# Query high-half rounding on the Pool engine in the attention phase, with the staging buffer it reads

A Trainium2 kernel in raw Bass, reviewed for correctness before it was run.

## The reference

~~~python
import jax, jax.numpy as jnp
from jax import lax
import numpy as np
D_MODEL = 1024
BATCH = 1
SEQ = 512
DEPTH = 2
N_A = DEPTH // 2
N_B = DEPTH - N_A
M_HEADS = 4
M_QK = D_MODEL // (2 * M_HEADS)
M_V = D_MODEL // M_HEADS
M_CHUNK = 64
GATE_CAP = 15.0
M_IN = 2 * M_HEADS * M_QK + 2 * D_MODEL + 2 * M_HEADS
F_HEADS = 16
F_HD = D_MODEL // F_HEADS
Q_BLOCK = 128
KV_OUT = 2 * D_MODEL + F_HEADS
D_FF = ((-(-8 * D_MODEL // 3) + 255) // 256) * 256
EPS = 1e-6
kernel_name = "yoco_mlstm_fox_hybrid"
def rmsnorm(x, g):
    xf = x.astype(jnp.float32)
    y = xf * lax.rsqrt(jnp.mean(xf * xf, axis=-1, keepdims=True) + EPS)
    return (y * g.astype(jnp.float32)).astype(x.dtype)
def softcap(a, cap):
    return cap * jnp.tanh(a / cap)
def mlstm_chunkwise(q, k, v, ig, lf):
    B, H, S, dk = q.shape
    dv = v.shape[-1]
    L = M_CHUNK
    nc = S // L
    q = q * dk ** -0.5
    def to_chunks(a):
        return jnp.moveaxis(a.reshape(B, H, nc, L, *a.shape[3:]), 2, 0)
    qc, kc, vc, ic, fc = (to_chunks(a) for a in (q, k, v, ig, lf))
    causal = jnp.tril(jnp.ones((L, L), dtype=bool))
    def step(carry, inp):
        C, n, m = carry
        qb, kb, vb, ib, fb = inp
        b = jnp.cumsum(fb, axis=-1)
        dmat = jnp.where(causal, b[..., :, None] - b[..., None, :] + ib[..., None, :], -jnp.inf)
        inter = b + m[..., None]
        m_t = jnp.maximum(inter, jnp.max(dmat, axis=-1))
        w = jnp.exp(dmat - m_t[..., None])
        a = jnp.exp(inter - m_t)
        s = jnp.einsum('bhtd,bhsd->bhts', qb, kb) * w
        num = a[..., None] * jnp.einsum('bhtd,bhde->bhte', qb, C) + jnp.einsum('bhts,bhse->bhte', s, vb)
        den = a * jnp.einsum('bhtd,bhd->bht', qb, n) + jnp.sum(s, axis=-1)
        h = num / jnp.maximum(jnp.abs(den), jnp.exp(-m_t))[..., None]
        bl = b[..., -1]
        ws = bl[..., None] - b + ib
        m_new = jnp.maximum(bl + m, jnp.max(ws, axis=-1))
        a_c = jnp.exp(bl + m - m_new)
        ws = jnp.exp(ws - m_new[..., None])
        C = a_c[..., None, None] * C + jnp.einsum('bhs,bhsd,bhse->bhde', ws, kb, vb)
        n = a_c[..., None] * n + jnp.einsum('bhs,bhsd->bhd', ws, kb)
        return (C, n, m_new), h
    init = (jnp.zeros((B, H, dk, dv), jnp.float32), jnp.zeros((B, H, dk), jnp.float32),
            jnp.zeros((B, H), jnp.float32))
    _, h = lax.scan(step, init, (qc, kc, vc, ic, fc))
    return jnp.moveaxis(h, 0, 2).reshape(B, H, S, dv)
def mlstm_mixer(h, w_in, gate_b, hn_g, w_out):
    B, S, _ = h.shape
    dq = M_HEADS * M_QK
    proj = h @ w_in
    q, k, v, o, gi, gf = jnp.split(
        proj, [dq, 2 * dq, 2 * dq + D_MODEL, 2 * dq + 2 * D_MODEL, 2 * dq + 2 * D_MODEL + M_HEADS], axis=-1)
    heads = lambda a, d: a.reshape(B, S, M_HEADS, d).transpose(0, 2, 1, 3).astype(jnp.float32)
    q, k, v = heads(q, M_QK), heads(k, M_QK), heads(v, M_V)
    ig = softcap((gi + gate_b[:M_HEADS]).astype(jnp.float32), GATE_CAP).transpose(0, 2, 1)
    lf = jax.nn.log_sigmoid(softcap((gf + gate_b[M_HEADS:]).astype(jnp.float32), GATE_CAP)).transpose(0, 2, 1)
    hh = mlstm_chunkwise(q, k, v, ig, lf)
    hh = hh * lax.rsqrt(jnp.mean(hh * hh, axis=-1, keepdims=True) + EPS)
    hh = hh.transpose(0, 2, 1, 3).reshape(B, S, D_MODEL) * hn_g.astype(jnp.float32)
    y = jax.nn.sigmoid(o.astype(jnp.float32)) * hh
    return y.astype(h.dtype) @ w_out
def shared_kv(x, cs, g, mod_w, mod_b, w, f_b):
    B, S, _ = x.shape
    sh, sc = jnp.split((cs @ mod_w + mod_b)[:, None, :], 2, axis=-1)
    h = rmsnorm(x, g) * (1 + sc) + sh
    p = h @ w
    k, v, fg = jnp.split(p, [D_MODEL, 2 * D_MODEL], axis=-1)
    heads = lambda a: a.reshape(B, S, F_HEADS, F_HD).transpose(0, 2, 1, 3)
    logf = jax.nn.log_sigmoid((fg + f_b).astype(jnp.float32))
    F = jnp.cumsum(logf, axis=1).transpose(0, 2, 1)
    return heads(k), heads(v), F
def fox_attention(q, k, v, F):
    S = q.shape[2]
    scale = F_HD ** -0.5
    outs = []
    for i in range(S // Q_BLOCK):
        q0, q1 = i * Q_BLOCK, (i + 1) * Q_BLOCK
        qb, kb, vb = q[:, :, q0:q1], k[:, :, :q1], v[:, :, :q1]
        logits = (jnp.einsum('bhqd,bhkd->bhqk', qb, kb).astype(jnp.float32) * scale
                  + F[:, :, q0:q1, None] - F[:, :, None, :q1])
        mask = (q0 + jnp.arange(Q_BLOCK))[:, None] >= jnp.arange(q1)[None, :]
        p = jax.nn.softmax(jnp.where(mask, logits, -jnp.inf), axis=-1).astype(vb.dtype)
        outs.append(jnp.einsum('bhqk,bhkd->bhqd', p, vb))
    return jnp.concatenate(outs, axis=2)
def fox_mixer(h, k, v, F, w_q, w_out):
    B, S, _ = h.shape
    q = (h @ w_q).reshape(B, S, F_HEADS, F_HD).transpose(0, 2, 1, 3)
    o = fox_attention(q, k, v, F)
    return o.transpose(0, 2, 1, 3).reshape(B, S, D_MODEL) @ w_out
def swiglu(h, w_in, w_out):
    g, u = jnp.split(h @ w_in, 2, axis=-1)
    return (jax.nn.silu(g) * u) @ w_out
def setup_inputs(seed: int = 0) -> dict:
    key = jax.random.key(seed)
    ks = iter(jax.random.split(key, 32))
    D = D_MODEL
    nrm = lambda shape, s: jax.random.normal(next(ks), shape, jnp.float32) * s
    return {
        "x": nrm((BATCH, SEQ, D), 1.0),
        "c": nrm((BATCH, D), 1.0),
        "mod_w": nrm((DEPTH, D, 6 * D), D ** -0.5),
        "mod_b": nrm((DEPTH, 6 * D), 0.02),
        "mix_pre_g": 1.0 + nrm((DEPTH, D), 0.02),
        "mix_post_g": 1.0 + nrm((DEPTH, D), 0.02),
        "ffn_pre_g": 1.0 + nrm((DEPTH, D), 0.02),
        "ffn_post_g": 1.0 + nrm((DEPTH, D), 0.02),
        "ffn_w_in": nrm((DEPTH, D, 2 * D_FF), D ** -0.5),
        "ffn_w_out": nrm((DEPTH, D_FF, D), D_FF ** -0.5),
        "a_w_in": nrm((N_A, D, M_IN), D ** -0.5),
        "a_gate_b": nrm((N_A, 2 * M_HEADS), 0.02),
        "a_hnorm_g": 1.0 + nrm((N_A, D), 0.02),
        "a_w_out": nrm((N_A, D, D), D ** -0.5),
        "kv_norm_g": 1.0 + nrm((D,), 0.02),
        "kv_mod_w": nrm((D, 2 * D), D ** -0.5),
        "kv_mod_b": nrm((2 * D,), 0.02),
        "kv_w": nrm((D, KV_OUT), D ** -0.5),
        "kv_fgate_b": nrm((F_HEADS,), 0.02),
        "b_w_q": nrm((N_B, D, D), D ** -0.5),
        "b_w_out": nrm((N_B, D, D), D ** -0.5),
    }
def reference(x, c, mod_w, mod_b, mix_pre_g, mix_post_g, ffn_pre_g, ffn_post_g, ffn_w_in, ffn_w_out,
              a_w_in, a_gate_b, a_hnorm_g, a_w_out, kv_norm_g, kv_mod_w, kv_mod_b, kv_w, kv_fgate_b,
              b_w_q, b_w_out):
    cs = jax.nn.silu(c)
    k_sh = v_sh = F_sh = None
    for l in range(DEPTH):
        sh1, sc1, g1, sh2, sc2, g2 = jnp.split((cs @ mod_w[l] + mod_b[l])[:, None, :], 6, axis=-1)
        h = rmsnorm(x, mix_pre_g[l]) * (1 + sc1) + sh1
        if l < N_A:
            y = mlstm_mixer(h, a_w_in[l], a_gate_b[l], a_hnorm_g[l], a_w_out[l])
        else:
            if l == N_A:
                k_sh, v_sh, F_sh = shared_kv(x, cs, kv_norm_g, kv_mod_w, kv_mod_b, kv_w, kv_fgate_b)
            y = fox_mixer(h, k_sh, v_sh, F_sh, b_w_q[l - N_A], b_w_out[l - N_A])
        x = x + g1 * rmsnorm(y, mix_post_g[l])
        h = rmsnorm(x, ffn_pre_g[l]) * (1 + sc2) + sh2
        x = x + g2 * rmsnorm(swiglu(h, ffn_w_in[l], ffn_w_out[l]), ffn_post_g[l])
    return x
_drawn_inputs = setup_inputs
def setup_inputs(seed=0):
    import zlib
    import numpy as np
    out = dict(_drawn_inputs(seed))
    spreads = {}
    factors = {'mix_post_g': 3.698,
     'ffn_pre_g': 3.455,
     'ffn_post_g': 4.344,
     'a_gate_b': 8.0,
     'a_hnorm_g': 4.951,
     'kv_norm_g': 6.351,
     'kv_mod_b': 5.334,
     'kv_fgate_b': 22.258}
    for name, (base, spread) in spreads.items():
        noise = np.random.default_rng([zlib.crc32(name.encode()), seed]).standard_normal(out[name].shape)
        drawn = base * np.exp(spread * noise) if base else spread * noise
        out[name] = __import__('jax').numpy.asarray(drawn.astype(out[name].dtype))
    for name, factor in factors.items():
        out[name] = (out[name] * factor).astype(out[name].dtype)
    return out
~~~

## The kernel before

This version passed the check below.

Parts that the change does not touch are left out, as marked.

~~~python
from contextlib import ExitStack
import numpy as np
import concourse.bass as bass
from concourse import mybir
F32 = mybir.dt.float32
F32R = mybir.dt.float32r
BF16 = mybir.dt.bfloat16
ALU = mybir.AluOpType
ACT = mybir.ActivationFunctionType
AX_X = mybir.AxisListType.X
ds = bass.ds
P = 128
D = 1024
S = 512
KT = D // P
TT = S // P
HALF = 512
MH = 4
DK = D // (2 * MH)
DV = D // MH
FH = 16
HD = D // FH
PAIRS = FH // 2
FF = 2816
FT = FF // P
CAP = 15.0
EPS = 1e-6
WBIG = 2 * D
WSMALL = D
MIXBLK = 16
BIG = MIXBLK + FT
PERL = BIG + FT
UNITS = 14
NEG = -1.0e30
FREE = 1
(SH1_0, SC1_0, G1_0, SH2_0, SC2_0, G2_0, KVSH, KVSC, SH1_1, SC1_1, G1_1, SH2_1, SC2_1, G2_1) = range(UNITS)
ACC = 5
GAINS = ["mix0", "ffn0", "kv", "mix1", "ffn1", "hn", "c"]
CB = UNITS * KT
COL = {n: CB + i * KT for i, n in enumerate(GAINS)}
CMG = CB + len(GAINS) * KT
CFG = CMG + 1
NCOL = CFG + 1
# ... lines 44 to 59 left out
def build(nc, x_in, wbig, wsmall, mods, cols, rows, gw0, gw1, out):
    ctx = ExitStack()
    with ctx:
        def sb(name, shape, dt=F32):
            return ctx.enter_context(nc.sbuf_tensor(name, shape, dt))
        sems = {}
        def sem(name):
            if name not in sems:
                sems[name] = ctx.enter_context(nc.semaphore(name))
# ... lines 69 to 93 left out
        trib = sb("trib", [P, 2, P], BF16)
        epsc = sb("epsc", [P, 1])
        gwr = sb("gwr", [P, KT, 36])
        gwh = sb("gwh", [P, KT, 36], F32R)
        gwl = sb("gwl", [P, KT, 36], F32R)
        hb = sb("hb", [P, 2, HALF])
        xt = [xn[:], hb[:].rearrange("p a n -> p (a n)")]
        a0 = (nc.sbuf_base + 31) // 32 * 32
        room = nc.sbuf_usable_end - a0
        def place(tag, want):
            at, got = a0, {}
            for name, shape, dt in want:
                size = int(np.prod(shape[1:])) * (2 if dt == BF16 else 4)
                got[name] = nc.alloc_sbuf_tensor_at(f"{tag}_{name}", shape, dt, offset=at)
                at += (size + 31) // 32 * 32
            assert at - a0 <= room, (tag, at - a0, room)
            return got
        A = place("a", [("qk", [P, 8, S], F32), ("v", [P, TT, MH, DV + 1], F32), ("og", [P, TT, D], F32),
                        ("sT", [P, TT, S], F32), ("Mp", [P, S], F32R), ("gc", [P, TT, 36], F32)])
        acc_at = m_at + 2 * D * 4
        A["wT"] = acc[:, 0, :].rearrange("p (a n) -> p a n", a=2)
        A["kst"], A["w4"] = acc[:, 1, 0:S], acc[:, 1, S:2 * S]
        A["Mh"] = nc.alloc_sbuf_tensor_at("a_Mh", [P, S], F32R, offset=acc_at + (D + S) * 4)
        off = a0 + (8 * S + TT * MH * (DV + 1) + TT * D) * 4
        G = {}
        for i, name in enumerate(["th", "L", "nB", "G2"]):
            G[name] = nc.alloc_sbuf_tensor_at(f"g_{name}", [P, S], F32, offset=off + i * S * 4)
        B = place("b", [("k", [P, PAIRS, S], F32), ("v", [P, TT, D], F32), ("q", [P, PAIRS, S], F32),
                        ("PT", [P, TT, S], F32), ("nF", [P, S], F32R)])
        B["qhi"] = nc.alloc_sbuf_tensor_at("b_qhi", [P, 2, S], F32R, offset=m_at)
        B["qlo"] = nc.alloc_sbuf_tensor_at("b_qlo", [P, 2, S], F32R, offset=m_at + D * 4)
        B["nFm"] = nc.alloc_sbuf_tensor_at("b_nFm", [P, 2, S], F32R, offset=acc_at + 4 * D * 4)
        B["Pm"] = brow[:].rearrange("p a (b n) -> p (a b) n", b=2)
        B["vst"] = xn[:, 0:TT * P].rearrange("p (a n) -> p a n", a=TT)
        offb = a0 + (PAIRS * S + TT * D + PAIRS * S) * 4
        GB = {}
        for i, name in enumerate(["a", "mn", "L", "F"]):
            GB[name] = nc.alloc_sbuf_tensor_at(f"gb_{name}", [P, S], F32, offset=offb + i * S * 4)
        F = place("f", [("act", [P, FT, S], F32), ("sg", [P, 2, S], F32), ("ahi", [P, 2, S], F32R),
                        ("alo", [P, 2, S], F32R)])
        ps = ctx.enter_context(nc.psum_tensor("ps", [P, 8, HALF], F32))
        w_in = [sem("w_in0"), sem("w_in1")]
        whi_ok = [sem("whi_ok0"), sem("whi_ok1")]
        wlo_ok = [sem("wlo_ok0"), sem("wlo_ok1")]
        w_used = [sem("w_used0"), sem("w_used1")]
        m_in = [sem("m_in0"), sem("m_in1")]
        m_used = [sem("m_used0"), sem("m_used1")]
        acc_ok = sem("acc_ok")
        consts_in, rows_in, x_in_ok = sem("consts_in"), sem("rows_in"), sem("x_in_ok")
        setup_pool, setup_dve = sem("setup_pool"), sem("setup_dve")
        block = ctx.enter_context(nc.Block())
        @block.sync
        def _(sp):
            sp.dma_start(ct[:], cols).then_inc(consts_in, 16)
            for one in whi_ok + wlo_ok + w_used:
                sp.sem_inc(one, FREE)
            for name in ("act0_0", "act0_1", "act1_0", "act1_1", "yh"):
                sp.sem_inc(sem(name), FREE)
            for tt in range(TT):
                sp.dma_start(x[:, tt, :], x_in[tt * P:(tt + 1) * P, :]).then_inc(x_in_ok, 16)
            sp.dma_start(gwr[:], gw0).then_inc(sem("gw_in"), 16)
            def load(src, width, index, slot, order):
                sp.wait_ge(whi_ok[slot], order + FREE)
                sp.wait_ge(wlo_ok[slot], order + FREE)
                sp.dma_start(w_raw[:, slot, 0:width],
                             src[ds(index, 1)].rearrange("a p n -> p (a n)")).then_inc(w_in[slot], 16)
            for l in range(2):
                if l == 1:
                    sp.wait_ge(sem("gw_split"), 1)
                    sp.dma_start(gwr[:], gw1).then_inc(sem("gw_in"), 16)
                with sp.Fori(0, BIG // 2) as i:
                    for s in range(2):
                        load(wbig, WBIG, l * BIG + 2 * i + s, s, l * PERL // 2 + i)
                with sp.Fori(0, FT // 2) as i:
                    for s in range(2):
                        load(wsmall, WSMALL, l * FT + 2 * i + s, s, (l * PERL + BIG) // 2 + i)
            for tt in range(TT):
                sp.wait_ge(sem("x_new3"), tt + 1)
                sp.dma_start(out[tt * P:(tt + 1) * P, :], x[:, tt, :]).then_inc(sem("stored"), 16)
            sp.wait_ge(sem("stored"), 16 * TT)
        @block.gpsimd
        def _(pool):
            g = nc.gpsimd
            chain = Chain(pool, sem("pool_self"))
            chain(g.memset(ident[:], 0.0))
            chain(g.memset(identb[:], 0.0))
            chain(g.memset(trib[:], 0.0))
            chain(g.memset(ones[:], 1.0))
            chain(g.memset(epsc[:], EPS))
            chain.wait()
            for m in (ident, identb):
                chain(g.affine_select(out=m[:], in_=m[:], compare_op=ALU.not_equal, fill=1.0, base=0,
                                      pattern=[[-1, P]], channel_multiplier=1))
            chain(g.affine_select(out=trib[:, 0, :], in_=trib[:, 0, :], compare_op=ALU.is_ge, fill=NEG, base=0,
                                  pattern=[[1, P]], channel_multiplier=-1))
            chain(g.affine_select(out=trib[:, 1, :], in_=trib[:, 1, :], compare_op=ALU.is_ge, fill=NEG, base=0,
                                  pattern=[[-1, P]], channel_multiplier=1))
            chain.wait()
            g.engine_nop().then_inc(setup_pool, 1)
            def split(slot, width, order):
                pool.wait_ge(whi_ok[slot], order + 1 + FREE)
                pool.wait_ge(w_used[slot], order + FREE)
                g.tensor_tensor(w_lo[:, slot, 0:width], w_raw[:, slot, 0:width],
                                w_hi[:, slot, 0:width].bitcast(F32), ALU.subtract).then_inc(wlo_ok[slot], 1)
            for l in range(2):
                with pool.Fori(0, BIG // 2 if l == 0 else 7) as i:
                    for s in range(2):
                        split(s, WBIG, l * PERL // 2 + i)
                if l == 1:
                    def queries(i, hh, first):
                        r = slice(64 * hh, 64 * hh + 64)
                        pool.wait_ge(sem("qs"), i + 1)
                        if not first:
                            pool.wait_ge(sem("S_mm"), 8 * i - 4 + 4 * hh)
                            pool.wait_ge(sem("qlo"), 2 * i + hh)
                        g.tensor_copy(B["qhi"][r, hh, :], hb[r, 0, :]).then_inc(sem("qhi"), 1)
                        pool.wait_ge(sem("qhi"), 2 * i + hh + 1)
                        g.tensor_tensor(B["qlo"][r, hh, :], hb[r, 0, :], B["qhi"][r, hh, :].bitcast(F32),
                                        ALU.subtract).then_inc(sem("qlo"), 1)
                    pool.wait_ge(sem("k_hi"), 1)
                    pool.wait_ge(sem("qst0"), 1)
                    queries(0, 0, True)
                    for pairs in (slice(0, 1), slice(1, PAIRS)):
                        pool.wait_ge(sem("qlo"), 1)
                        g.tensor_tensor(h_lo[:, pairs, :], B["k"][:, pairs, :], h_hi[:, pairs, :].bitcast(F32),
                                        ALU.subtract).then_inc(sem("k_lo"), 1)
                    pool.wait_ge(sem("k_lo"), 2)
                    queries(0, 1, True)
                    with pool.Fori(1, PAIRS) as i:
                        for hh in range(2):
                            queries(i, hh, False)
                    pool.wait_ge(sem("qlo"), FH)
                    with pool.Fori(7, BIG // 2) as i:
                        for s in range(2):
                            split(s, WBIG, l * PERL // 2 + i)
                with pool.Fori(0, FT // 2) as i:
                    for s in range(2):
                        split(s, WSMALL, (l * PERL + BIG) // 2 + i)
        @block.scalar
        def _(act):
            a = nc.scalar
            me = Chain(act, sem("act_self"))
            def cast(slot, width, order):
                act.wait_ge(w_in[slot], 16 * (order + 1))
                act.wait_ge(w_used[slot], order + FREE)
                a.copy(w_hi[:, slot, 0:width], w_raw[:, slot, 0:width]).then_inc(whi_ok[slot], 1)
            def fetch(index, slot, order):
                act.wait_ge(m_used[slot], order)
                act.dma_start(m_raw[:, slot, :], mods[ds(index, 1)].rearrange("a p n -> p (a n)")
                              ).then_inc(m_in[slot], 16)
            def fetch_unit(u, chunks=range(KT)):
                for j in chunks:
                    if u * KT + j + 2 >= UNITS * KT:
                        break
                    fetch(u * KT + j + 2, j % 2, u * (KT // 2) + j // 2 + 1)
            def fetch_rows(n, before):
                if before:
                    act.wait_ge(sem("gp_ok"), before)
                act.dma_start(brow[:], rows[n].partition_broadcast(P)).then_inc(rows_in, 16)
            def square_sum(src, col, tt, n, sem_std):
                me(a.activation(junk[:, 0:D], src, ACT.Square, accum_out=st[:, col, tt:tt + 1]))
                me.wait()
                a.activation(st[:, col + 1, tt:tt + 1], st[:, col, tt:tt + 1], ACT.Sqrt, bias=epsc[:],
                             scale=1.0 / n).then_inc(sem_std, 1)
            def affine(tag, scale, shift):
                act.wait_ge(sem(f"tr{tag}"), TT)
                for f in range(KT):
                    if f >= 2:
                        act.wait_ge(sem(f"h{tag}"), f - 1)
                    a.activation(hb[:, f % 2, :], ps[:, f, :], ACT.Identity, scale=scale[:, f:f + 1],
                                 bias=(shift[:, f:f + 1] if shift is not None else 0.0)
                                 ).then_inc(sem(f"hb{tag}"), 1)
            def resid_norm(r, tag, scale, shift):
                order = [("y", 0), ("y", 1), ("x", 0), ("y", 2), ("x", 1), ("y", 3), ("x", 2), ("x", 3)]
                for kind, tt in order:
                    if kind == "y":
                        act.wait_ge(sem(f"y{r}"), tt + 1)
                        square_sum(ps[:, 2 * tt:2 * tt + 2, :], 0, tt, D, sem(f"ystd{r}"))
                    elif tag is not None:
                        act.wait_ge(sem(f"x_new{r}"), tt + 1)
                        square_sum(x[:, tt, :], 3, tt, D, sem(f"xstd{tag}"))
                if tag is not None:
                    affine(tag, scale, shift)
            def ffn(l):
                base = l * PERL // 2 + MIXBLK // 2
                down = (l * PERL + BIG) // 2
                def tile(n, s, width):
                    if True:
                        act.wait_ge(sem(f"g{l}"), 2 * n + s + 1)
                        act.wait_ge(sem(f"act{l}_{s}"), n + FREE)
                        a.activation(F["sg"][:, s, :], ps[:, 2 * s, :], ACT.Silu).then_inc(sem(f"sg{l}"), 1)
                        cast(s, width, base + n + 1)
                if l == 0:
                    with act.Fori(0, 5) as i:
                        for q in range(2):
                            for s in range(2):
                                tile(2 * i + q, s, WBIG)
                                for j in range(4 * q + 2 * s, 4 * q + 2 * s + 2):
                                    fetch((G2_0 + i) * KT + j + 2, j % 2, (G2_0 + i) * (KT // 2) + j // 2 + 1)
                    for s in range(2):
                        tile(10, s, WSMALL)
                else:
                    with act.Fori(0, FT // 2 - 1) as i:
                        for s in range(2):
                            tile(i, s, WBIG)
                    for s in range(2):
                        tile(FT // 2 - 1, s, WSMALL)
                with act.Fori(0, FT // 2 - 1) as i:
                    for s in range(2):
                        cast(s, WSMALL, down + i + 1)
                if l == 0:
                    for s in range(2):
                        cast(s, WBIG, PERL // 2)
            act.wait_ge(consts_in, 16)
            a.activation(cs[:], ct[:, COL["c"]:COL["c"] + KT], ACT.Silu).then_inc(sem("cs"), 1)
            fetch(0, 0, 0)
            fetch(1, 1, 0)
            fetch_rows(0, 0)
            fetch_unit(SH1_0)
            fetch_unit(SC1_0)
            act.wait_ge(setup_pool, 1)
            act.wait_ge(x_in_ok, 16 * TT)
            for tt in range(TT):
                square_sum(x[:, tt, :], 3, tt, D, sem("xstd0"))
            for s in range(2):
                cast(s, WBIG, 0)
            act.wait_ge(sem("fin0"), 1)
            affine("0", gsc, gsh)
            for i in range(2):
                for s in range(2):
                    fetch_unit(G1_0 + i, range(4 * s, 4 * s + 4))
# ... lines 325 to 443 left out
        def _(dve):
            v = nc.vector
            me = Chain(dve, sem("dve_self"))
            mult, add, sub, mx = ALU.mult, ALU.add, ALU.subtract, ALU.max
            def unit(u, a_slot, chunks=range(KT)):
                for j in chunks:
# ... lines 450 to 455 left out
                    else:
                        dve.wait_ge(m_used[(j - 1) % 2], u * (KT // 2) + (j - 1) // 2 + 1)
                        ins = v.scalar_tensor_tensor(dst, m_raw[:, j % 2, :], c, dst, mult, add)
                    ins.then_inc(m_used[j % 2], 1)
            def fin_cols(psb, u_sh, u_sc, gain, dst_g, dst_s):
                me(v.tensor_tensor(dst_s, psb[:, 0:KT], ct[:, u_sh * KT:(u_sh + 1) * KT], add))
                me(v.tensor_tensor(st[:, 6:8, :].rearrange("p a n -> p (a n)"), psb[:, KT:2 * KT],
                                   ct[:, u_sc * KT:(u_sc + 1) * KT], add))
                me.wait()
                return v.scalar_tensor_tensor(dst_g, st[:, 6:8, :].rearrange("p a n -> p (a n)"), 1.0,
                                              ct[:, COL[gain]:COL[gain] + KT], add, mult)
            def fin_gate(banks, a_slot, n):
                dve.wait_ge(rows_in, 16 * (n + 1))
                me(v.tensor_tensor(acc[:, a_slot, :], ps[:, banks:banks + 2, :].rearrange("p a n -> p (a n)"),
                                   brow[:, 0, :], add))
                me.wait()
                return v.tensor_tensor(acc[:, a_slot, :], acc[:, a_slot, :], brow[:, 1, :], mult)
# ... lines 473 to 482 left out
            def split(tag):
                for f in range(KT):
                    dve.wait_ge(sem(f"hb{tag}"), f + 1)
                    me(v.tensor_copy(h_hi[:, f, :], hb[:, f % 2, :]))
                    me.wait()
                    v.tensor_tensor(h_lo[:, f, :], hb[:, f % 2, :], h_hi[:, f, :].bitcast(F32), sub
                                    ).then_inc(sem(f"h{tag}"), 1)
            def update(r, gp):
                for tt in range(TT):
# ... lines 492 to 499 left out
                    dve.wait_ge(sem(f"yread{r}"), tt + 1)
                    v.tensor_tensor(x[:, tt, :], x[:, tt, :], xt[tt % 2], add).then_inc(sem(f"x_new{r}"), 1)
            def resid_norm(r, tag, gp):
                update(r, gp)
# ... lines 504 to 577 left out
            me.wait()
            me(v.tensor_tensor(two[:, 0:FH], ident[:, 0:FH], ident[:, 32:32 + FH], add))
            me(v.tensor_tensor_scan(G["nB"][0:4, :], A["w4"][0:4, :], G["L"][0:4, :], 0.0, mult, add))
            me.wait()
            me(v.scalar_tensor_tensor(G["G2"][0:4, :], G["th"][0:4, :], CAP, G["nB"][0:4, :], mult, add))
            me.wait()
            me(v.tensor_tensor_scan(G["L"][0:4, :], A["w4"][0:4, :], G["G2"][0:4, :], 0.0, mult, mx))
            me.wait()
            v.tensor_tensor(A["w4"][0:4, :], G["nB"][0:4, :], G["L"][0:4, :], sub).then_inc(sem("nbm"), 1)
            dve.wait_ge(sem("nbm"), 1)
            me(v.tensor_copy(A["Mp"][0:4, :], G["L"][0:4, :]))
            me.wait()
            me(v.tensor_tensor(A["Mp"][32:36, :], G["L"][0:4, :], A["Mp"][0:4, :].bitcast(F32), sub))
            me.wait()
            for gg in range(2):
                unit(SC2_0, SC2_0 % ACC, range(4 * gg, 4 * gg + 4))
                dve.wait_ge(w_used[1], 3 + gg + FREE)
                for tt in range(TT):
                    v.tensor_copy(A["v"][:, tt, 2 * gg:2 * gg + 2, 0:DV],
                                  ps[:, 4 * (gg % 2) + tt, :].rearrange("p (h n) -> p h n", h=2)
                                  ).then_inc(sem("v"), 1)
            dve.wait_ge(sem("gt_mm"), 1)
            me(v.tensor_copy(A["gc"][:], ps[:, 3, 0:TT * 36].rearrange("p (t n) -> p t n", t=TT)))
            me.wait()
            v.engine_nop().then_inc(sem("gc"), 1)
            dve.wait_ge(sem("gp_mm0"), 1)
            fin_gate(1, G1_0 % ACC, 0).then_inc(sem("gp_ok"), 1)
            fin_cols(ps[:, 0, 0:16], SH2_0, SC2_0, "ffn0", gs2[:, 0, 0, :], gs2[:, 0, 1, :]
                     ).then_inc(sem("fin1"), 1)
            def stabiliser(h):
                if not (isinstance(h, int) and h == 0):
                    dve.wait_ge(sem("E"), h)
                v.tensor_scalar(A["Mh"][:], A["Mp"][:].bitcast(F32), two[:, ds(h, 1)], -1.0, mult, mult
                                ).then_inc(sem("Mh"), 1)
            def weigh(h):
                for sb_ in range(TT):
                    n = S - sb_ * P
                    dve.wait_ge(sem("kq"), 4 * h + sb_ + 1)
                    dve.wait_ge(sem("wT"), 4 * h + sb_ + 1)
                    v.scalar_tensor_tensor(A["sT"][:, sb_, sb_ * P:S], ps[:, 1 + sb_ % 2, 0:n], float(DK) ** -0.5,
                                           A["wT"][:, sb_ % 2, 0:n], mult, mult).then_inc(sem(f"sT_{sb_ % 2}"), 1)
            def outputs(h):
                dve.wait_ge(sem("num"), h + 1)
                den = ps[:, 4:8, DV:DV + 1].rearrange("p t o -> p (t o)")
                em = A["gc"][:, :, ds(32 + h, 1)].rearrange("p t o -> p (t o)")
                me(v.scalar_tensor_tensor(st[:, 0, :], den, -1.0, em, mult, mx))
                me.wait()
                me(v.tensor_tensor(st[:, 1, :], den, st[:, 0, :], mx))
                me.wait()
                v.reciprocal(st[:, 2, :], st[:, 1, :]).then_inc(sem("rden"), 1)
                dve.wait_ge(sem("rden"), h + 1)
                for tt in range(TT):
                    o = A["og"][:, tt, ds(h * DV, DV)]
                    dve.wait_ge(sem("hsq"), TT * h + tt + 1)
                    v.scalar_tensor_tensor(o, ps[:, 4 + tt, 0:DV], st[:, 2, tt:tt + 1], o, mult, mult
                                           ).then_inc(sem("yh"), 1)
            dve.wait_ge(sem("og"), 8)
            stabiliser(0)
            weigh(0)
            with dve.Fori(0, MH - 1) as h:
                me.loop(h, 2)
                stabiliser(h + 1)
                outputs(h)
                weigh(h + 1)
            me.end(MH - 1)
            outputs(MH - 1)
            dve.wait_ge(sem("hstd"), 1)
            me(v.reciprocal(hs[:, 0, :], hs[:, 1, :]))
            me.wait()
            dve.wait_ge(sem("yh"), MH * TT + FREE)
            for tt in range(TT):
                for h in range(MH):
                    o = A["og"][:, tt, h * DV:(h + 1) * DV]
                    v.tensor_scalar(o, o, hs[:, 0, h * TT + tt:h * TT + tt + 1], None, mult
                                    ).then_inc(sem("xny0"), 1)
            split("y0")
            resid_norm(0, "1", G1_0 % ACC)
            ffn(0)
            resid_norm(1, "2", G2_0 % ACC)
            dve.wait_ge(sem("gw_in"), 32)
            me(v.tensor_copy(gwh[:], gwr[:]))
            me.wait()
            v.tensor_tensor(gwl[:], gwr[:], gwh[:].bitcast(F32), sub).then_inc(sem("gw_split"), 1)
            for i in range(2):
                for s in range(2):
                    unit(G1_1 + i, i, range(4 * s, 4 * s + 4))
                    n = 2 * i + s
                    dve.wait_ge(w_used[s], PERL // 2 + i + 1 + FREE)
                    v.tensor_copy(B["k"][:, 2 * n:2 * n + 2, :], ps[:, 2 * s:2 * s + 2, :]).then_inc(sem("k"), 1)
            me(v.memset(B["nF"][:].bitcast(F32), 0.0))
            dve.wait_ge(sem("lf1"), 1)
            me(v.tensor_scalar(GB["mn"][0:FH, :], ps[0:FH, 4, :], ct[0:FH, CFG:CFG + 1], 0.0, add, ALU.min))
            me.wait()
            me(v.tensor_tensor(GB["L"][0:FH, :], GB["L"][0:FH, :], GB["mn"][0:FH, :], sub))
            me(v.memset(GB["a"][0:FH, :], 1.0))
            me.wait()
            me(v.tensor_tensor_scan(GB["F"][0:FH, :], GB["a"][0:FH, :], GB["L"][0:FH, :], 0.0, mult, add))
            me.wait()
            me(v.tensor_copy(B["nF"][0:FH, :], GB["F"][0:FH, :]))
            me.wait()
            v.tensor_tensor(B["nF"][32:32 + FH, :], GB["F"][0:FH, :], B["nF"][0:FH, :].bitcast(F32), sub
                            ).then_inc(sem("nF"), 1)
            for gg in range(2):
                dve.wait_ge(w_used[1], PERL // 2 + 3 + gg + FREE)
                for tt in range(TT):
                    v.tensor_copy(B["v"][:, tt, gg * HALF:(gg + 1) * HALF], ps[:, 4 * (gg % 2) + tt, :]
                                  ).then_inc(sem("v1"), 1)
            normalise("q", fresh=False)
            split("q")
            for i in range(2):
                for s in range(2):
                    unit(SC2_1 + i, 2 + i, range(4 * s, 4 * s + 4))
                    n = 2 * i + s
                    dve.wait_ge(w_used[s], PERL // 2 + 4 + i + 1 + FREE)
                    v.tensor_scalar(B["q"][:, 2 * n:2 * n + 2, :], ps[:, 2 * s:2 * s + 2, :], float(HD) ** -0.5,
                                    None, mult).then_inc(sem("q"), 1)
            dve.wait_ge(sem("gp_mm2"), 1)
            fin_gate(0, G1_1 % ACC, 2).then_inc(sem("gp_ok"), 1)
            fin_cols(ps[:, 2, 0:16], SH2_1, SC2_1, "ffn1", gs2[:, 0, 0, :], gs2[:, 0, 1, :]
                     ).then_inc(sem("fin3"), 1)
            dve.wait_ge(m_used[1], UNITS * KT // 2)
            me(v.tensor_copy(h_hi[:], B["k"][:]))
            me(v.memset(B["qhi"][:].bitcast(F32), 0.0))
            me(v.memset(B["qlo"][:].bitcast(F32), 0.0))
            me.wait()
            v.engine_nop().then_inc(sem("k_hi"), 1)
            v.engine_nop().then_inc(sem("qst0"), 1)
            dve.wait_ge(sem("nF"), 1)
            def pair_queries(i):
                dve.wait_ge(sem("q"), 4)
                if not (isinstance(i, int) and i == 0):
                    dve.wait_ge(sem("qlo"), 2 * i)
                v.tensor_copy(hb[:, 0, :], B["q"][:, ds(i, 1), :].rearrange("p a n -> p (a n)")
                              ).then_inc(sem("qs"), 1)
            def decay_row(head):
                v.tensor_scalar(B["nFm"][:, head[1], :], B["nF"][:].bitcast(F32), two[:, ds(head[0], 1)], None, mult
                                ).then_inc(sem("nFm"), 1)
            def output(i, hh):
                dve.wait_ge(sem("ov"), 2 * i + hh + 1)
                r = slice(64 * hh, 64 * hh + 64)
                v.tensor_copy(B["q"][r, ds(i, 1), :].rearrange("p a n -> p (a n)"), ps[r, 6 + hh, :]
                              ).then_inc(sem("oc"), 1)
            def pair(i, first, last=False):
                def top(hh, tb):
                    dve.wait_ge(sem("S_mm"), 8 * i + 4 * hh + tb + 1)
                    v.tensor_reduce(st[:, 0, tb:tb + 1], ps[:, tb, 0:(tb + 1) * P], AX_X, mx, negate=True
                                    ).then_inc(sem("nmax"), 1)
                def scale(hh, tb):
                    dve.wait_ge(sem("Pe"), 8 * i + 4 * hh + tb + 1)
                    me(v.reciprocal(st[:, 2, tb:tb + 1], st[:, 1, tb:tb + 1]))
                    me.wait()
                    v.tensor_scalar(B["Pm"][:, tb, 0:(tb + 1) * P], B["Pm"][:, tb, 0:(tb + 1) * P],
                                    st[:, 2, tb:tb + 1], None, mult).then_inc(sem("Pn"), 1)
                for hh in range(2):
                    top(hh, 0)
                    decay_row((2 * i + hh + 1, 1 - hh))
                    if hh == 0 and not last:
                        pair_queries(i + 1)
                    top(hh, 1)
                    scale(hh, 0)
                    top(hh, 2)
                    scale(hh, 1)
                    top(hh, 3)
                    if hh == 1:
                        output(i, 0)
                    elif not first:
                        output(i - 1, 1)
                    scale(hh, 2)
                    scale(hh, 3)
            decay_row((0, 0))
            pair_queries(0)
            pair(0, True)
            with dve.Fori(1, PAIRS - 1) as i:
                me.loop(i, 8, 1)
                pair(i, False)
            me.end(PAIRS - 2)
            pair(PAIRS - 1, False, True)
            output(PAIRS - 1, 1)
            dve.wait_ge(sem("oc"), FH)
            for f in range(KT):
                me(v.tensor_copy(h_hi[:, f, :], B["q"][:, f, :]))
                me.wait()
                v.tensor_tensor(h_lo[:, f, :], B["q"][:, f, :], h_hi[:, f, :].bitcast(F32), sub
                                ).then_inc(sem("o"), 1)
            resid_norm(2, "3", G1_1 % ACC)
            ffn(1)
            resid_norm(3, None, G2_1 % ACC)
        @block.tensor
        def _(pe):
            t = nc.tensor
            def parts(order, s):
                pe.wait_ge(whi_ok[s], order + 1 + FREE)
                pe.wait_ge(wlo_ok[s], order + 1 + FREE)
            def three(dst, l_hi, l_lo, r_hi, r_lo, start, stop):
                t.matmul(dst, l_hi, r_lo, start=start, stop=False)
                t.matmul(dst, l_lo, r_hi, start=False, stop=False)
                return t.matmul(dst, l_hi, r_hi, start=False, stop=stop)
            def features(order, s, bank, arriving=None):
                parts(order, s)
                whi = w_hi[:, s, :].rearrange("p (k n) -> p k n", k=KT)
                wlo = w_lo[:, s, :].rearrange("p (k n) -> p k n", k=KT)
                for m in range(2):
                    for k in range(KT):
                        if arriving is not None and m == 0:
                            pe.wait_ge(sem(f"h{arriving}"), k + 1)
                        last = three(ps[:, bank + m, :], whi[:, k, m * P:(m + 1) * P], wlo[:, k, m * P:(m + 1) * P],
                                     h_hi[:, k, :], h_lo[:, k, :], k == 0, k == KT - 1)
                last.then_inc(w_used[s], 1)
            def tokens(order, bank):
                for s in range(2):
                    parts(order, s)
                    whi = w_hi[:, s, :].rearrange("p (k n) -> p k n", k=4)
                    wlo = w_lo[:, s, :].rearrange("p (k n) -> p k n", k=4)
                    for tt in range(TT):
                        for k4 in range(4):
                            k = 4 * s + k4
                            c = slice(tt * P, (tt + 1) * P)
                            last = three(ps[:, bank + tt, :], h_hi[:, k, c], h_lo[:, k, c], whi[:, k4, :],
                                         wlo[:, k4, :], k == 0, k == KT - 1)
                    last.then_inc(w_used[s], 1)
            def adaln_cols(bank, col, unit):
                for f in range(KT):
                    last = t.matmul(ps[:, bank, col + f:col + f + 1], acc[:, unit % ACC, f * P:(f + 1) * P],
                                    ones[:, 0:1], start=True, stop=True)
                return last
            def adaln_row(bank, unit):
                for half in range(2):
                    last = t.matmul(ps[:, bank + half, :], ones[:], acc[:, unit % ACC, half * HALF:(half + 1) * HALF],
                                    start=True, stop=True)
                return last
            def transpose(tag, src=None):
                for tt in range(TT):
                    pe.wait_ge(sem(f"xn{tag}"), tt + 1 if src is None else MH * (tt + 1))
                    for k in range(KT):
                        tile = xt[tt % 2] if src is None else src[:, tt, :]
                        last = t.transpose(ps[:, k, tt * P:(tt + 1) * P], tile[:, k * P:(k + 1) * P], ident[:])
                    last.then_inc(sem(f"tr{tag}"), 1)
            def gate_mm(m, done):
                for k in range(KT):
                    last = three(ps[0:m, 4, :], gwh[:, k, 0:m], gwl[:, k, 0:m], h_hi[:, k, :], h_lo[:, k, :],
# ... lines 818 to 998 left out
            def scores(pair, hh, tb, first=False):
# ... lines 1000 to 1007 left out
                if not first:
                    pe.wait_ge(sem("Pe"), 8 * pair + 4 * hh + tb - 3)
                t.matmul(ps[:, tb, 0:n], B["qhi"][:, hh, c], klo, start=True, stop=False)
                t.matmul(ps[:, tb, 0:n], B["qlo"][:, hh, c], khi, start=False, stop=False)
                t.matmul(ps[:, tb, 0:n], B["qhi"][:, hh, c], khi, start=False, stop=False)
                t.matmul(ps[:, tb, 0:n], ones_r[:], B["nFm"][:, hh, 0:n], start=False, stop=False)
                t.matmul(ps[:, tb, n - P:n], identb[:], trib[:, 1, :], start=False, stop=True
# ... lines 1015 to 1048 left out
_SHAPE = (1, S, D)
# ... lines 1050 to 1089 left out
def kernel(**inputs):
# ... lines 1091 to 1095 left out
    aps = [nc.dram_tensor(f"in_{n}", v.shape, F32, kind="ExternalInput").ap() for n, v in arrays.items()]
    out = nc.dram_tensor("out_y", (S, D), F32, kind="ExternalOutput").ap()
# ... lines 1098 to 1101 left out
~~~

## The change

The attention phase splits each pair of query heads into a rounded high part and a low remainder, both produced on the Pool engine from the staging buffer `hb`. This version produces the high part with a two-input `tensor_tensor` add instead of a `tensor_copy`: the staged query plus a plane of zeros. The zeros live in `hb[:, 1, :]`, which the attention phase does not use for staging. The Vector engine clears that plane once, beside the other setup memsets, before it releases Pool.

~~~diff
--- before.py
+++ after.py
@@ -205,9 +205,9 @@
                         pool.wait_ge(sem("qs"), i + 1)
                         if not first:
                             pool.wait_ge(sem("S_mm"), 8 * i - 4 + 4 * hh)
                             pool.wait_ge(sem("qlo"), 2 * i + hh)
-                        g.tensor_copy(B["qhi"][r, hh, :], hb[r, 0, :]).then_inc(sem("qhi"), 1)
+                        g.tensor_tensor(B["qhi"][r, hh, :], hb[r, 0, :], hb[r, 1, :], ALU.add).then_inc(sem("qhi"), 1)
                         pool.wait_ge(sem("qhi"), 2 * i + hh + 1)
                         g.tensor_tensor(B["qlo"][r, hh, :], hb[r, 0, :], B["qhi"][r, hh, :].bitcast(F32),
                                         ALU.subtract).then_inc(sem("qlo"), 1)
                     pool.wait_ge(sem("k_hi"), 1)
@@ -698,8 +698,9 @@
             dve.wait_ge(m_used[1], UNITS * KT // 2)
             me(v.tensor_copy(h_hi[:], B["k"][:]))
             me(v.memset(B["qhi"][:].bitcast(F32), 0.0))
             me(v.memset(B["qlo"][:].bitcast(F32), 0.0))
+            me(v.memset(hb[:, 1, :], 0.0))
             me.wait()
             v.engine_nop().then_inc(sem("k_hi"), 1)
             v.engine_nop().then_inc(sem("qst0"), 1)
             dve.wait_ge(sem("nF"), 1)
~~~

## The check

The check is the build for the chip, then a run in the instruction-level simulator with its race detector on. The run must end, and the outputs must be finite and agree with the reference within bounds. The ways it can end:

A. it passes
B. a data race: two accesses to the same memory (SBUF, PSUM or DRAM) that nothing orders, a PSUM bank conflict among them
C. a semaphore race: a wait that different increments can meet, or an increment or clear that is not ordered with a wait and can change what the wait sees
D. deadlock or hang: instructions wait on each other for ever, whether the build finds the cycle, the simulator stops, or the run times out
E. NaN or inf turns up in an output or on the way
F. wrong values: finite, but they differ from the reference by more than the check allows
G. a read of memory that was never written or still holds another tile's data, or an access out of bounds
H. the build refuses the kernel: no space, an operand or instruction that the hardware rules do not allow, or a check of the builder such as low-precision accumulation
I. the chip stops the program with an error

## The review, before the run

**Zero plane: ordering of the write (the least trusted place).** `hb[:, 1, :]` is shared. `xt[1]` is the whole of `hb`, and `affine` and `split` alternate on `hb[:, f % 2, :]`. Before the new memset its last users are those of tag "q".
- PE transposes read `xt[1]`. ACT waits for `trq` to reach 4 before `affine` writes `hb`.
- ACT's write at f = 7 raises `hbq` to 8, and DVE's `split("q")` waits for `f + 1` = 8.
- DVE's own last read, the f = 7 subtract, raises `hq` to 8. PE's `features` waits `k + 1` up to 8 when given `arriving`, then raises `w_used`. DVE waits for `w_used[s]` at `PERL // 2 + 4 + i + 1 + FREE` before it reaches the memset.

Every earlier access is therefore ordered before the memset.

**Zero plane: memset to Pool.** The memset goes through `me(...)`, and `me.wait()` follows it. Only then do the two `engine_nop` instructions raise `k_hi` and `qst0`. Pool waits on both before `queries(0, 0, True)`. All 128 partitions and 512 columns are written, so both `r` slices, 0–63 and 64–127, read zeros and never unwritten bytes.

**Does anything dirty the plane during the eight pairs?** `pair_queries` writes only `hb[:, 0, :]`. `B["Pm"]` lies in `brow`, `B["vst"]` in `xn`, `qhi` and `qlo` at `m_at`, and `nFm` in the `acc` area. `hb` is its own allocation below `a0`, so none of the B tensors overlaps it. The next visible writers are `update(2)` through `xt[1]` and the affine of tag "3", both after attention. The left-out ACT attention code cannot be read here. A scratch use of `hb[:, 1, :]` there would break this, but no visible alias suggests one.

**Reuse after attention.** Pool's last read of the plane is the add for i = 7, hh = 1. Pool waits for `qhi` = 16 before the subtract that raises `qlo` to 16. The last scores need that `qlo`, and DVE waits for `S_mm` up to 64 and `oc` = 16 before `resid_norm(2, ...)`. The rewrite is ordered after the read.

**Staged query and `qhi`.** The add still reads `hb[r, 0, :]` after `qs` reaches i + 1. `pair_queries(i)` overwrites that plane only after `qlo` reaches 2i, which implies the earlier adds and subtracts have finished. Overwriting `qhi[r, hh]` still waits for `S_mm` at `8 * i - 4 + 4 * hh`. For i = 1 that is 4 and 8, the end of the same half's previous scores.

**Counts.** One `qhi` increment per call is kept, 16 in all. The extra `me` increment is outside every loop. `me.loop(i, 8, 1)` still sees eight reciprocals a trip, four for each of two halves, so only the base moves by one.

**Shapes and legality.** Output and both inputs are [64, 512] on the same partitions, with F32 inputs and an F32R output. Pool already runs `tensor_tensor` from F32 into F32R for `w_lo`, `k_lo` and `qlo`. All operands are in SBUF; no PSUM is touched. The new DVE instruction is a memset with no tensor inputs, so the cross-quadrant two-input hazard described in the Trainium skill (VectorE: DVE Perf Modes) does not arise.

**Numerics.** q + 0 is exact in fp32; only −0.0 becomes +0.0. The result is rounded on the write to F32R as before, and `qlo` is taken against the stored `qhi`, so the pair still rebuilds q. The only doubt is a different rounding in the add path, which the existing F32R writers make unlikely.

**Speed.** The Trainium skill (GPSIMD Engine Reference) says two-input Pool operations are slower because both reads share one port. That can lengthen the run but changes no ordering.

A 92%, B 2%, C 1%, D 1%, E 1%, F 2%, G 0.5%, H 0.5%, I 0%.

Forecast: A

## The result

The version passed the check.

## An earlier try

An earlier version of this change was refused by the build:

~~~text
AssertionError: tensor_tensor on nc.gpsimd: max with in0 dt.float32, in1 dt.float32 and out dt.float32r has no Pool-engine datapath: with a floating-point out the Pool engine runs only pow, or add, subtract and mult on floating-point inputs (neuron-cc: NCC_IBIR766 "the Pool engine only supports pow/add/subtract/mult for float TensorTensor", or NCC_IXCG966 / NCC_IXCG083 when in0 is a 32- or 64-bit integer); use nc.vector.tensor_tensor
  line 1098, in kernel: build(nc, *aps, out)
  line 174, in build: @block.gpsimd
  line 215, in _: queries(0, 0, True)
  line 209, in queries: g.tensor_tensor(B["qhi"][r, hh, :], hb[r, 0, :], hb[r, 0, :], ALU.max).then_inc(sem("qhi"), 1)
~~~

From that version to this one:

~~~diff
--- before.py
+++ after.py
@@ -200,19 +200,19 @@
                     for s in range(2):
                         split(s, WBIG, l * PERL // 2 + i)
                 if l == 1:
                     def queries(i, hh, first):
                         r = slice(64 * hh, 64 * hh + 64)
                         pool.wait_ge(sem("qs"), i + 1)
                         if not first:
                             pool.wait_ge(sem("S_mm"), 8 * i - 4 + 4 * hh)
                             pool.wait_ge(sem("qlo"), 2 * i + hh)
-                        g.tensor_tensor(B["qhi"][r, hh, :], hb[r, 0, :], hb[r, 0, :], ALU.max).then_inc(sem("qhi"), 1)
+                        g.tensor_tensor(B["qhi"][r, hh, :], hb[r, 0, :], hb[r, 1, :], ALU.add).then_inc(sem("qhi"), 1)
                         pool.wait_ge(sem("qhi"), 2 * i + hh + 1)
                         g.tensor_tensor(B["qlo"][r, hh, :], hb[r, 0, :], B["qhi"][r, hh, :].bitcast(F32),
                                         ALU.subtract).then_inc(sem("qlo"), 1)
                     pool.wait_ge(sem("k_hi"), 1)
                     pool.wait_ge(sem("qst0"), 1)
                     queries(0, 0, True)
                     for pairs in (slice(0, 1), slice(1, PAIRS)):
                         pool.wait_ge(sem("qlo"), 1)
                         g.tensor_tensor(h_lo[:, pairs, :], B["k"][:, pairs, :], h_hi[:, pairs, :].bitcast(F32),
@@ -693,18 +693,19 @@
                                     None, mult).then_inc(sem("q"), 1)
             dve.wait_ge(sem("gp_mm2"), 1)
             fin_gate(0, G1_1 % ACC, 2).then_inc(sem("gp_ok"), 1)
             fin_cols(ps[:, 2, 0:16], SH2_1, SC2_1, "ffn1", gs2[:, 0, 0, :], gs2[:, 0, 1, :]
                      ).then_inc(sem("fin3"), 1)
             dve.wait_ge(m_used[1], UNITS * KT // 2)
             me(v.tensor_copy(h_hi[:], B["k"][:]))
             me(v.memset(B["qhi"][:].bitcast(F32), 0.0))
             me(v.memset(B["qlo"][:].bitcast(F32), 0.0))
+            me(v.memset(hb[:, 1, :], 0.0))
             me.wait()
             v.engine_nop().then_inc(sem("k_hi"), 1)
             v.engine_nop().then_inc(sem("qst0"), 1)
             dve.wait_ge(sem("nF"), 1)
             def pair_queries(i):
                 dve.wait_ge(sem("q"), 4)
                 if not (isinstance(i, int) and i == 0):
                     dve.wait_ge(sem("qlo"), 2 * i)
                 v.tensor_copy(hb[:, 0, :], B["q"][:, ds(i, 1), :].rearrange("p a n -> p (a n)")
~~~

## Which parts matter

Each of these was run through the same check:

- the change without its part at lines 209 to 209 (from `g.tensor_copy(B["qhi"][r, hh, :], hb[r, 0, :]).then_inc(sem("qhi"), 1)`) of the kernel before: passed the check
- the change without its part at lines 702 to 702 (from `me.wait()`) of the kernel before: passed the check

## Why

**The opcode.** The earlier try differed from this version in two ways. It had no memset, and its high-half line was `g.tensor_tensor(B["qhi"][r, hh, :], hb[r, 0, :], hb[r, 0, :], ALU.max)`. The build refused it at that line. The message says that with a floating-point output Pool runs "only pow, or add, subtract and mult on floating-point inputs". The present line has the same kind of operands, F32 inputs and an F32R output, but uses `ALU.add`, which is on that list, and it builds. By the message, swapping only the operator back to `max` would be refused at the same point, whatever the synchronisation looks like (not run).

**Memset before Pool's read.** In DVE's order come `me(v.memset(hb[:, 1, :], 0.0))`, then `me.wait()`, then the two `engine_nop` instructions that raise `k_hi` and `qst0`. Pool waits for both before `queries(0, 0, True)`. The earlier users of the plane, the affine and `split` of tag "q", are behind DVE's waits on `hbq` and `w_used`. With the memset after the two nops, `k_hi` and `qst0` would no longer order it before Pool's first add; only the wait on `qs`, which a DVE copy in `pair_queries(0)` raises, would be left, and only if the memset came before that copy (not run).

**The plane during attention.** `pair_queries` writes only `hb[:, 0, :]`. Pool's reads of `hb[r, 1, :]` run over all eight pairs, and the race detector reported nothing. So no unordered writer touched the plane in that run, the left-out ACT code included.

**The zeros do not decide the check.** The part named at line 702 is the insertion in front of `me.wait()`, that is, the memset. The change without it passed. Pool then added whatever the plane held. By the visible lines that is the last feature chunk, f = 7, of the "q" affine: written and finite.

This survives because the low half is computed from the stored high half: `hb[r, 0, :]` minus `B["qhi"][r, hh, :].bitcast(F32)`. With stale content g, `qhi` is about q + g and `qlo` is about −g. Up to rounding, their sum is still q.

The score products `qhi·klo`, `qlo·khi` and `qhi·khi` add up to (qhi + qlo)·khi + qhi·klo. That is about q·k + g·klo, plus the rounding of a `qlo` that is now large. The error therefore carries a factor the size of a rounding remainder, the key's or that of `qlo`, and is not the size of g·k. The run shows that it stayed within the bounds.

With zeros, g = 0 and, if the add rounds as the copy does, the split is the one the old copy gave, up to the sign of a zero. Had the low half been made from a separate rounding of the query instead of the stored `qhi`, a stale plane would have entered the scores whole (not run).

**The memset alone.** The change without its line 209, that is, `tensor_copy` kept and the memset added, also passed. Clearing the plane at that point therefore takes no data that the check can see and orders nothing wrongly.

**Counts.** One `qhi` increment per call remains: two halves times eight pairs is 16. `queries` waits for `2 * i + hh + 1` as before. The added `me` increment lies outside `dve.Fori(1, PAIRS - 1)`, where each trip still makes eight reciprocals to match `me.loop(i, 8, 1)`. The same `me(...)` memset inside `pair` without a change to that 8 would no longer match the chain's count (not run).

**Not settled.** No run shows that the plane stays zero through attention, because the check also accepts non-zero content. Nor does any run give the margin left without the memset.

## On a chip

The pass leaves open whether Pool on a chip rounds the F32R result of an add exactly as it rounds the copy; nothing shown covers this. It also leaves the time open: the Trainium skill's GPSIMD Engine Reference says two-input Pool operations are slower because both reads share one port, and no timing was shown.

## The review in hindsight

The forecast A was right. Among the steps it rested on was the chain from the memset through `me.wait()` and the two nops to Pool's waits on `k_hi` and `qst0`, together with the count of 16 `qhi` increments.

Two steps left something out. The review said "A scratch use of `hb[:, 1, :]` there would break this". That is right about the plane staying zero, and an unordered write would indeed be a race. Non-zero content as such need not fail the check, as the passing run without the memset shows. The Numerics paragraph already held the reason: "`qlo` is taken against the stored `qhi`, so the pair still rebuilds q". It was not carried over to a stale plane.

Legality was closed with "Pool already runs `tensor_tensor` from F32 into F32R", but the cases cited all use `ALU.subtract`. The earlier try had the same dtypes and was refused for `max`, so the operator needed its own argument.

## What to carry to other kernels

When an elementwise operation on Pool is swapped for another, check the operator against what Pool supports for that output type; matching dtypes and shapes with existing lines is not enough. In a high/low split, look at what is subtracted to form the low half: if it is the stored high half, a finite error in the high half can largely cancel, and an output check may pass without the part that was meant to prevent it. A passing run therefore does not prove that an initialisation is needed or that its values hold; run the kernel without it to see whether the check notices, and do not take a pass there as proof that it can be dropped.
